# A change to a kernel

A Trainium2 kernel in Tile. Each change is traced through the code before it is run; then its result is given, and at the end why.

## The inputs

From the reference program:

~~~python
D_MODEL = 1024
BATCH = 1
SEQ = 1024
DEPTH = 1
MEM_LEN = 256
MAX_POS_OFFSET = 1024
ML_HEADS = 4
ML_DQK = 128
ML_DV = 256
ML_CHUNK = 64
ML_CONV = 4
DA_HEADS = 8
DA_DHEAD = 64
DA_DV = 2 * DA_DHEAD
Q_BLOCK = 128
ROPE_THETA = 10000.0
XA_HEADS = 4
XA_DHEAD = D_MODEL // XA_HEADS
FFN_HIDDEN = -(-8 * D_MODEL // (3 * 256)) * 256
ALPHA = (2.0 * DEPTH) ** 0.25
BETA = (8.0 * DEPTH) ** -0.25
LN_EPS = 1e-5
ML_QK_W = 2 * ML_HEADS * ML_DQK
ML_V_W = ML_HEADS * ML_DV
ML_O_W = ML_HEADS * ML_DV
ML_IF_W = 2 * ML_HEADS
DA_Q_W = DA_HEADS * 2 * DA_DHEAD
DA_K_W = DA_HEADS * 2 * DA_DHEAD
DA_V_W = DA_HEADS * DA_DV
GATE_W = 2 * D_MODEL
IN_SIZES = (ML_QK_W, ML_V_W, ML_O_W, ML_IF_W, DA_Q_W, DA_K_W, DA_V_W, GATE_W)
IN_DIM = ML_QK_W + ML_V_W + ML_O_W + ML_IF_W + DA_Q_W + DA_K_W + DA_V_W + GATE_W
F_GATE_OFFSET = ML_QK_W + ML_V_W + ML_O_W + ML_HEADS
kernel_name = 'hybrid_mlstm_diffattn_gated_deepnorm'
_first_inputs = setup_inputs
~~~

The reference program's inputs, by name, type and shape:

~~~text
x: float32 [1, 1024, 1024]
mem: float32 [1, 256, 1024]
positions: int32 [1, 1024]
w_in: float32 [1, 1024, 8200]
b_in: float32 [1, 8200]
conv_w: float32 [1, 4, 1024]
conv_b: float32 [1, 1024]
ml_norm_w: float32 [1, 1024]
lam_q1: float32 [1, 64]
lam_k1: float32 [1, 64]
lam_q2: float32 [1, 64]
lam_k2: float32 [1, 64]
da_norm_w: float32 [1, 1024]
w_proj_a: float32 [1, 1024, 1024]
w_proj_b: float32 [1, 1024, 1024]
w_mix_out: float32 [1, 1024, 1024]
ln1_g: float32 [1, 1024]
ln1_b: float32 [1, 1024]
w_xq: float32 [1, 1024, 1024]
w_xk: float32 [1, 1024, 1024]
w_xv: float32 [1, 1024, 1024]
w_xo: float32 [1, 1024, 1024]
ln2_g: float32 [1, 1024]
ln2_b: float32 [1, 1024]
w_ffn_gate: float32 [1, 1024, 2816]
w_ffn_up: float32 [1, 1024, 2816]
w_ffn_down: float32 [1, 2816, 1024]
ln3_g: float32 [1, 1024]
ln3_b: float32 [1, 1024]
~~~

## The kernel

This version passes the check below. Parts that the changes do not touch are left out, as marked.

~~~python
import heapq
import math
from collections import deque
from contextlib import ExitStack
import numpy as np
import concourse.bass as bass
import concourse.tile as tile
from concourse import mybir
from concourse._compat import with_exitstack
F = mybir.dt.float32
R = mybir.dt.float32r
I32 = mybir.dt.int32
AF = mybir.ActivationFunctionType
OP = mybir.AluOpType
AX = mybir.AxisListType
# ... lines 16 to 19 left out
KT = 8
MEM = 256
FT = 22
ALPHA = 2.0 ** 0.25
LAM_INIT = 0.8 - 0.6 * math.exp(-0.3 * 0)
EPS = 1e-5
BIG = 1e30
NEG = -1e30
AHEAD = 200
X_AT = (3, 4, 6, 7, 9, 10, 12, 13)
NROPE = 5
NRAW = 4
AHEAD_T = 80
NG_A = 5
NVO = 2
FILL = (("G", "q0", "P", "G"), ("P", "q1"), ("G", "q2", "P", "G"), ("P", "G"), ("G", "q3", "P", "G"), ("P", "G"),
        ("G", "P", "G"), ("h0", "v0", "h1", "v1", "h2", "v2", "h3", "v3", "Y"))
PUMP_K = 4
PUMP_S = 1
PUMP_T = 2
# ... lines 40 to 45 stand in the diff
    def __init__(self):
        self.queue = deque()
        self.cur = None
        self.done = set()
        self.t = 0
        self.due = []
        self.n = 0
    def add(self, name, gen):
        self.queue.append((name, gen))
    def later(self, quanta, fn):
        heapq.heappush(self.due, (self.t + quanta, self.n, fn))
        self.n += 1
# ... lines 58 to 78 left out
    def drain(self):
        while self.step():
            pass
    def flush(self):
        while self.due:
            heapq.heappop(self.due)[2]()
def bcast(ap, n):
    return bass.AP(tensor=ap.tensor, offset=ap.offset, ap=[[0, 128], [1, n]])
@with_exitstack
def hybrid_layer(ctx: ExitStack, tc: tile.TileContext, a: dict, out: bass.AP):
    nc = tc.nc
    V, S, G, PE = nc.vector, nc.scalar, nc.gpsimd, nc.tensor
    dma = nc.sync.dma_start
    cst = ctx.enter_context(tc.tile_pool(name="cst", bufs=1))
    wp = ctx.enter_context(tc.tile_pool(name="wp", bufs=3))
    xp = ctx.enter_context(tc.tile_pool(name="xp", bufs=4))
    ps = ctx.enter_context(tc.tile_pool(name="ps", bufs=4, space=PSUM))
    dr = ctx.enter_context(tc.tile_pool(name="dr", bufs=1, space=DRAM))
    ctx.enter_context(tc.manual_schedule(engines={mybir.EngineType.PE}))
    W = Weave()
    turn = {"h": 0, "l": 0, "plan": None}
    hi_plan = ["s", "g"]
    lo_plan = ["v", "v", "v", "g"]
    def to_hi(dst, src, eng=None):
        if eng is None:
            eng = hi_plan[turn["h"] % len(hi_plan)]
            turn["h"] += 1
        if eng == "s":
            S.activation(dst, src, AF.Copy)
        elif eng == "g":
            G.tensor_scalar(dst, src, 1.0, 0.0, op0=OP.mult, op1=OP.add)
        else:
            V.tensor_copy(dst, src)
    def to_lo(dst, src, hi, eng=None):
        if eng is None:
            eng = lo_plan[turn["l"] % len(lo_plan)]
            turn["l"] += 1
        (V if eng == "v" else G).tensor_tensor(dst, src, hi.bitcast(F), op=OP.subtract)
    def mm(o, l, r, start=False, stop=False):
        PE.matmul(o, l, r, start=start, stop=stop, skip_group_check=True)
    def mm3(o, l, r, start=False, stop=False):
        mm(o, l[0], r[0], start=start)
        mm(o, l[0], r[1])
        mm(o, l[1], r[0], stop=stop)
    def load_w(src, pool=None):
        with tc.high_priority(offset=AHEAD):
            raw = (pool or wp).tile([128, 1024], F, tag="wraw", name="wraw", bufs=NRAW if pool else 3)
            n = int(np.prod(src.shape[1:]))
            dst = raw[:, :n]
            if len(src.shape) == 3:
                dst = dst.rearrange("p (k c) -> p k c", k=src.shape[1])
            dma(dst, src)
        return raw
    def split_w(src, pool=None):
        n = src.shape[-1]
        eh, el = turn["plan"] or (None, None)
        hi = (pool or wp).tile([128, 512], R, tag="whi", name="whi", bufs=6 if pool else 4)
        lo = (pool or wp).tile([128, 512], R, tag="wlo", name="wlo", bufs=6 if pool else 4)
        with tc.high_priority(offset=AHEAD):
            to_hi(hi[:, :n], src, eh)
            to_lo(lo[:, :n], src, hi[:, :n], el)
        return hi, lo
    def split_all(src, n=1024, pool=None):
        return [split_w(src[:, s:min(s + 512, n)], pool) for s in range(0, n, 512)]
    def cut(pair, c0, c1):
        return pair[0][:, c0:c1], pair[1][:, c0:c1]
    def acc_tile(name="acc"):
        return ps.tile([128, 512], F, tag="acc", name=name, bufs=3)
    def sm_tile(name="sm"):
        return ps.tile([128, 512], F, tag="sm", name=name, bufs=5)
    def g_fm(wsrc, acts, evac, pool=None, w=None):
        w = w or split_all(load_w(wsrc, pool), 1024, pool)
        for j, (ah, al) in enumerate(acts):
            n = ah.shape[-1]
            acc = acc_tile()
            for k in range(KT):
                mm3(acc[:, :n], cut(w[k // 4], (k % 4) * 128, (k % 4) * 128 + 128), (ah[:, k, :], al[:, k, :]),
                    k == 0, k == KT - 1)
                yield
            evac(j, acc)
    def g_tm(wsrc, nk, units, evac):
        w = []
        for g0 in range(0, nk, 4):
            gn = min(4, nk - g0)
            w += split_all(load_w(wsrc[:, g0:g0 + gn, :]), gn * 256)
        for u, ((ah, al), c0) in enumerate(units):
            acc = acc_tile()
            for k in range(nk):
                wk = cut(w[k // 2], (k % 2) * 256, (k % 2) * 256 + 256)
                for i in range(2):
                    c = slice(c0 + i * 128, c0 + i * 128 + 128)
                    mm3(acc[:, i * 256:(i + 1) * 256], (ah[:, k, c], al[:, k, c]), wk,
                        k == 0 and i == 0, k == nk - 1)
                yield
            evac(u, acc)
    def big4(pool, tag, bufs):
        return [(pool.tile([128, 8, 512], R, tag=tag, name="bh", bufs=bufs),
                 pool.tile([128, 8, 512], R, tag=tag, name="bl", bufs=bufs)) for _ in range(2)]
    def load_slab(dst, k, src, pool=None):
        raw = load_w(src, pool)
        for h in range(2):
            hs = slice(h * 512, (h + 1) * 512)
            to_hi(dst[h][0][:, k, :], raw[:, hs])
            to_lo(dst[h][1][:, k, :], raw[:, hs], dst[h][0][:, k, :])
    def both(acts):
        return [(acts[u // 2], (u % 2) * 256) for u in range(4)]
    def half(act):
        return [(act, 0), (act, 256)]
    kv_d = dr.tile([2, 2, 8, 128, 256], F, name="kv_d")
    qk_d = dr.tile([4, 128, 8, 256], F, name="qk_d")
    vo_d = dr.tile([4, 128, 8, 256], F, name="vo_d")
# ... lines 190 to 194 left out
    xT = big4(xp, "big", 4)
    with tc.tile_pool(name="mp", bufs=1, reuse_waits="tile") as mp:
        memr = mp.tile([128, 8, 256], F, name="memr")
        mem = (mp.tile([128, 8, 256], R, name="memh"), mp.tile([128, 8, 256], R, name="meml"))
        def g_kv(i, f):
            def ev(j, acc):
                e = mp.tile([128, 2, 256], R, tag="ev", name="ev", bufs=6)
                to_hi(e[:, 0, :], acc[:, :256], "s")
                to_lo(e[:, 1, :], acc[:, :256], e[:, 0, :], "v")
                dma(kv_d[i, :, f].rearrange("a p c -> p a c"), e.bitcast(F))
            yield from g_fm(a["wxk" if i == 0 else "wxv"][f], [mem], ev, pool=mp, w=first if i + f == 0 else None)
        def g_x(k):
            load_slab(xT, k, a["xT"][:, k, :])
            yield from ()
# ... lines 209 to 214 left out
        with tc.high_priority(offset=AHEAD):
            w0 = mp.tile([128, 1024], F, tag="wraw", name="wraw", bufs=NRAW)
            w0_ = w0.rearrange("p (k c) -> p k c", k=8)
            for k in range(0, 8, 2):
                if k % 4 == 0:
                    dma(w0_[:, k:k + 4, :], a["wxk"][0][:, k:k + 4, :])
                dma(memr[:, k:k + 2, :], a["memT"][:, k:k + 2, :])
        first = []
        for k in range(0, 8, 2):
            if k % 4 == 0:
                turn["plan"] = ("v", "v")
                first.append(split_w(w0[:, k * 128:k * 128 + 512], mp))
                turn["plan"] = None
            with tc.high_priority(offset=AHEAD):
                to_hi(mem[0][:, k:k + 2, :], memr[:, k:k + 2, :], "s")
                to_lo(mem[1][:, k:k + 2, :], memr[:, k:k + 2, :], mem[0][:, k:k + 2, :], "v")
# ... lines 231 to 238 stand in the diff
    epsc = cst.tile([128, 1], F, name="epsc")
    V.memset(epsc, EPS)
    bfm = cst.tile([128, 48], F, name="bfm")
    dma(bfm, a["b_fm"])
    dag = cst.tile([128, 8], F, name="dag")
    dma(dag, a["dag"])
    V.tensor_scalar(dag, dag, 1.0 - LAM_INIT, None, op0=OP.mult)
    invf = cst.tile([128, 2], F, name="invf")
    dma(invf, a["c_inv"])
    pio2 = cst.tile([128, 1], F, name="pio2")
    V.memset(pio2, math.pi / 2)
    nlam = cst.tile([128, 1], F, name="nlam")
    with tc.tile_pool(name="lt", bufs=1, reuse_waits="tile") as lt:
        one_f = lt.tile([128, 128], F, name="one_f")
        V.memset(one_f, 1.0 / 128)
        V.tensor_copy(ones, one_f)
        lamv = lt.tile([128, 4, 64], F, name="lamv")
        dma(lamv, bass.AP(tensor=a["lam"].tensor, offset=a["lam"].offset, ap=[[0, 128], [64, 4], [1, 64]]))
        lsum = lt.tile([128, 2], F, name="lsum")
        lprod = lt.tile([128, 64], F, name="lprod")
        for i in range(2):
            V.tensor_tensor_reduce(lprod, lamv[:, 2 * i, :], lamv[:, 2 * i + 1, :], scale=1.0, scalar=0.0,
                                   op0=OP.mult, op1=OP.add, accum_out=lsum[:, i:i + 1])
        lexp = lt.tile([128, 2], F, name="lexp")
        S.activation(lexp, lsum, AF.Exp)
        V.tensor_tensor(nlam, lexp[:, 1:2], lexp[:, 0:1], op=OP.subtract)
# ... lines 265 to 270 stand in the diff
    with tc.tile_pool(name="ap", bufs=1, reuse_waits="tile") as A:
        ltbig = A.tile([128, 128], F, name="ltbig")
        dma(ltbig, a["c_ltbig"])
        bhalf = A.tile([128, 48], F, name="bhalf")
        V.tensor_scalar(bhalf, bfm, 0.5, None, op0=OP.mult)
        cw = A.tile([128, 32], F, name="cw")
        dma(cw, a["cw"])
        cb = A.tile([128, 8], F, name="cb")
        dma(cb, a["cb"])
        mlg = A.tile([128, 8], F, name="mlg")
        dma(mlg, a["mlg"])
# ... lines 282 to 285 left out
        dma(bv, bcast(a["b_v"], 1024))
        def g_proj_qk(h, which):
            t_ = which * 4 + h
            pad = A.tile([128, 1027], F, tag="pad", name="pad", bufs=2)
            V.memset(pad[:, 0:3], 0.0)
            def ev(j, acc):
                S.activation(pad[:, 3 + j * 512:3 + (j + 1) * 512], acc, AF.Identity, bias=bfm[:, t_:t_ + 1])
            yield from g_fm(a["wfm"][t_], xT, ev)
            y = A.tile([128, 1024], F, tag="y", name="y", bufs=4)
            V.tensor_scalar(y, pad[:, 0:1024], cw[:, t_ * 4:t_ * 4 + 1], cb[:, t_:t_ + 1], op0=OP.mult, op1=OP.add)
            for j in range(1, 4):
                V.scalar_tensor_tensor(y, pad[:, j:j + 1024], cw[:, t_ * 4 + j:t_ * 4 + j + 1], y,
                                       op0=OP.mult, op1=OP.add)
            sc = 0.5 * (128 ** -0.5 if which == 0 else 1.0)
            for j in range(2):
                th = A.tile([128, 512], F, tag="th", name="th", bufs=2)
                yj = y[:, j * 512:(j + 1) * 512]
                S.activation(th, yj, AF.Tanh, scale=0.5)
                G.tensor_scalar(th, th, sc, sc, op0=OP.mult, op1=OP.add)
                V.tensor_tensor(yj, yj, th, op=OP.mult)
            res["qk"[which], h] = y
        def g_first():
            v = A.tile([128, 8, 257], F, tag="v", name="v", bufs=2)
            G.memset(v[:, :, 256:257], 1.0)
            acc = [acc_tile() for _ in range(3)] + [sm_tile() for _ in range(5)]
            for k in range(KT):
                if k % 3 == 0:
                    raw = load_w(a["wv0"][:, k:min(k + 3, KT), :])
                w = split_w(raw[:, (k % 3) * 264:(k % 3) * 264 + 264])
                for i in range(8):
                    xh, xl = xT[i // 4]
                    c = slice((i % 4) * 128, (i % 4) * 128 + 128)
                    mm3(acc[i][:, :264], (xh[:, k, c], xl[:, k, c]), cut(w, 0, 264), k == 0, k == KT - 1)
                    if i % 2 == 1:
                        yield
            for i in range(8):
                V.tensor_tensor(v[:, i, 0:256], acc[i][:, :256], bv[:, 0:256], op=OP.add)
                S.activation(gtok[:, :, i], acc[i][:, 256:264], AF.Copy)
            res["v", 0] = v
        def g_proj_v(h):
            v = A.tile([128, 8, 257], F, tag="v", name="v", bufs=2)
            G.memset(v[:, :, 256:257], 1.0)
            def ev(u, acc):
                V.tensor_tensor(v[:, 2 * u:2 * u + 2, 0:256], acc.rearrange("p (i c) -> p i c", i=2),
                                bv[:, None, h * 256:(h + 1) * 256].to_broadcast([128, 2, 256]), op=OP.add)
            yield from g_tm(a["wvt"][h], KT, both(xT), ev)
            res["v", h] = v
        def g_proj_o(h, d):
            t_ = 8 + h * 2 + d
            og = A.tile([128, 1024], F, tag="og", name="og", bufs=3)
            def ev(j, acc):
                res["act2"] = S.activation(og[:, j * 512:(j + 1) * 512], acc, AF.Tanh, scale=0.5,
                                           bias=bhalf[:, t_:t_ + 1]).ins
            yield from g_fm(a["wfm"][t_], xT, ev)
            G.tensor_scalar(og, og, 0.5, 0.5, op0=OP.mult, op1=OP.add)
            res["o", h, d] = og
        def g_gate(i, pool, tag, bufs):
            def ev(j, acc):
                gt = pool.tile([128, 512], F, tag=tag, name="gt", bufs=bufs)
                S.activation(gt, acc, AF.Identity, bias=bfm[:, 32 + i:33 + i])
                dma(g_d[i][:, j * 512:(j + 1) * 512], gt)
            yield from g_fm(a["wfm"][32 + i], xT, ev)
        def mlstm(h):
# ... lines 349 to 357 left out
            pT = []
            for g in range(2):
                tp = sm_tile()
# ... lines 361 to 363 left out
                for c in range(4):
                    cc = 4 * g + c
                    S.activation(kw[:, cc, :], tp[:, c * 128:(c + 1) * 128], AF.Copy,
                                 scale=tok[:, 32 + h * 8 + cc:33 + h * 8 + cc])
# ... lines 368 to 370 left out
                for c in range(4):
# ... lines 372 to 374 left out
                    res["act"] = S.activation(wT[:, cs], Mb[:, cc, :], AF.Exp, scale=-1.0,
                                              bias=tok[:, h * 8 + cc:h * 8 + cc + 1]).ins
                pt = A.tile([128, 512], F, tag="pT", name="pT", bufs=2)
# ... lines 378 to 399 left out
            st = A.tile([128, 8, 6], F, tag="st", name="st", bufs=2)
            mv = A.tile([128, 8, 2], F, tag="mv", name="mv", bufs=2)
# ... lines 402 to 409 left out
            rs = A.tile([128, 8], F, tag="rs", name="rs", bufs=2)
# ... lines 411 to 419 left out
            for d in range(2):
                for g in range(2):
                    tp = sm_tile()
                    for c in range(4):
                        PE.transpose(tp[:, c * 128:(c + 1) * 128], hn[:, 4 * g + c, d * 128:(d + 1) * 128], ident)
                    hs = A.tile([128, 512], F, tag="wT", name="hs", bufs=2)
# ... lines 426 to 454 left out
        S.activation(sinT, ang, AF.Sin, scale=invf[:, 1:2])
        V.scalar_tensor_tensor(ang, ang, -1.0, ang, op0=OP.mult, op1=OP.max)
        S.activation(cosT, ang, AF.Sin, scale=-1.0, bias=pio2)
# ... lines 458 to 461 left out
        tp = sm_tile("tp")
        for j, g_ in enumerate((gi, gf)):
# ... lines 464 to 469 left out
        S.activation(gy, gy, AF.Exp, scale=-1.0)
        S.activation(gy, gy, AF.Ln, bias=1.0)
        glf = gall[:, 3, :]
        V.scalar_tensor_tensor(glf, gf, 0.0, gy, op0=OP.min, op1=OP.subtract)
# ... lines 474 to 485 left out
        V.tensor_tensor_scan(gb_, glf, gz, 0.0, op0=OP.add, op1=OP.add)
        gM = gall[:, 7, :]
        V.tensor_tensor(gM, gm, gb_, op=OP.subtract)
        gu = gall[:, 8, :]
        V.tensor_tensor(gu, gi, gb_, op=OP.subtract)
        gwi = gall[:, 9, :]
        S.activation(gwi, gM, AF.Exp, scale=-1.0, bias=gmp)
# ... lines 493 to 495 left out
        S.activation(gws, gu, AF.Exp, bias=gnl)
        gem = gall[:, 11, :]
        S.activation(gem, gm, AF.Exp, scale=-1.0)
# ... lines 499 to 502 left out
        dma(decb, bass.AP(tensor=dec_d.tensor, offset=dec_d.offset, ap=[[0, 128], [1, 32]]))
        tok = A.tile([128, 96], F, name="tok")
        W.drain()
        tp = sm_tile()
        for i, t_ in enumerate((gu, gws, gem)):
            PE.transpose(tp[:, i * 32:(i + 1) * 32], t_, ident[:32, :32])
        V.tensor_copy(tok, tp[:, :96])
        for h in range(4):
            W.drain()
# ... lines 512 to 518 left out
        W.drain()
    with tc.tile_pool(name="bp", bufs=1, reuse_waits="tile") as B:
        def g_rope(h, which):
            t_ = 16 + 8 * which + h
            if which == 0:
                dst = [B.tile([128, 1024], R, tag=f"Q{c}", name=f"Q{c}") for c in range(2)]
# ... lines 525 to 529 left out
            def ev(j, acc):
                js = slice(j * 512, (j + 1) * 512)
                raw = B.tile([128, 512], F, tag="rope", name="raw", bufs=NROPE)
                rot = B.tile([128, 512], F, tag="rope", name="rot", bufs=NROPE)
                S.activation(raw, acc, AF.Identity, bias=bfm[:, t_:t_ + 1])
                V.stream_shuffle(rot, raw, [i ^ 16 for i in range(32)])
                V.tensor_tensor(raw, raw, cosT[:, js], op=OP.mult)
                G.tensor_tensor(rot, rot, sinT[:, js], op=OP.mult)
                V.tensor_tensor(raw, raw, rot, op=OP.add)
                to_hi(dst[0][:, js], raw, "g")
                to_hi(dst[1][:, js], raw, "s")
                if which == 0:
                    mv_ = B.tile([128, 512], R, tag="rhl", name="rlo", bufs=1)
                    to_lo(mv_, raw, dst[0][:, js], "v")
                    src = (mv_[0:64], mv_[64:128])
                else:
                    mv_ = B.tile([128, 512], R, tag="rhl", name="rhi", bufs=1)
                    to_hi(mv_, raw, "v")
                    to_lo(klo[:, js], raw, mv_, "v")
                    src = (mv_[0:64], mv_[64:128])
                dma(dst[0][64:128, js].bitcast(F), src[0].bitcast(F))
                dma(dst[1][0:64, js].bitcast(F), src[1].bitcast(F))
            yield from g_fm(a["wfm"][t_], xT, ev)
        def g_vB(pr):
# ... lines 554 to 557 left out
            def ev(u, acc):
                vt = B.tile([128, 2, 256], F, tag="rope", name="vt", bufs=NROPE)
                V.tensor_tensor(vt, acc.rearrange("p (i c) -> p i c", i=2),
                                bvd[:, None, :].to_broadcast([128, 2, 256]), op=OP.add)
                for j in range(2):
                    s_ = vt[:, :, j * 128:(j + 1) * 128]
                    to_hi(vh[j][:, 2 * u:2 * u + 2, :], s_, "s")
                    to_lo(vl[j][:, 2 * u:2 * u + 2, :], s_, vh[j][:, 2 * u:2 * u + 2, :], "v")
# ... lines 566 to 572 left out
        def scores(h, g, qk):
            out_ = []
            for i in (2 * g, 2 * g + 1):
# ... lines 576 to 580 left out
                mx = B.tile([128, 2], F, tag="mx", name="mx", bufs=3)
                su = B.tile([128, 2], F, tag="ssum", name="ssum", bufs=3)
                for c in range(2):
                    run = None
                    for j, (c0, c1) in enumerate(cuts):
                        w = c1 - c0
                        sp = sm_tile("sp")
                        qs, cr = slice(i * 128, (i + 1) * 128), slice(c * 64, c * 64 + 64)
                        mm(sp[:, :w], qk[0][c][:, qs], qk[1][c][:, c0:c1], start=True)
                        mm(sp[:, :w], qk[0][c][cr, qs], qk[2][cr, c0:c1], stop=True)
                        if j < len(cuts) - 1:
                            run = B.tile([128, 1], F, tag="run", name="run", bufs=2)
                            V.tensor_scalar(e[c][:, c0:c1], sp[:, :w], 1.0, None, op0=OP.mult, op1=OP.max,
                                            accum_out=run)
                        else:
                            V.tensor_tensor_reduce(e[c][:, c0:c1], sp[:, :w], cmask[:, 512 - w:512], scale=1.0,
                                                   scalar=NEG if run is None else run, op0=OP.add, op1=OP.max,
                                                   accum_out=mx[:, c:c + 1])
                        yield PUMP_S
                V.tensor_scalar(mx, mx, -0.125, None, op0=OP.mult)
                for c in range(2):
                    S.activation(e[c][:, :n], e[c][:, :n], AF.Exp, scale=0.125, bias=mx[:, c:c + 1],
                                 accum_out=su[:, c:c + 1])
# ... lines 604 to 609 left out
        def values(h, g):
# ... lines 611 to 623 left out
            for kp in range(g + 1):
                tp = sm_tile("tp")
# ... lines 626 to 650 left out
            of = B.tile([128, 256], F, tag="of", name="of", bufs=1)
# ... lines 652 to 698 left out
        def attention():
            for h in range(8):
# ... lines 701 to 709 left out
                for g in range(4):
                    yield from scores(h, g, qk)
                    if g > 0:
                        yield from values(h, g - 1)
                yield from values(h, 3)
        def g_load(part):
            if part == 0:
                res["hT"] = big4(xp, "big", 4)
            hT = res["hT"]
            ks = slice(2 * part, 2 * part + 2)
# ... lines 720 to 723 left out
            yield from ()
# ... lines 725 to 727 left out
        def gate(i, pool, tag):
            gt = pool.tile([128, 1024], F, tag=tag, name="gt", bufs=2)
            dma(gt, g_d[i])
            S.activation(gt, gt, AF.Tanh, scale=0.5)
            G.tensor_scalar(gt, gt, 0.5, 0.5, op0=OP.mult, op1=OP.add)
            return gt
        def g_ya(f):
            gt = gate(f, rp, "tab")
            def ev(j, acc):
                V.tensor_tensor(gt[:, j * 512:(j + 1) * 512], acc, gt[:, j * 512:(j + 1) * 512], op=OP.mult)
            yield from g_fm(a["wpa"][f], res["hT"], ev)
            dma(g_d[f], gt)
        def add_fill(nm, h):
            if nm == "G":
                W.add("g", g_gate(next(gates), B, "rope", NROPE))
            elif nm == "P":
                addB(h + 1)
            elif nm[0] == "h":
                W.add("hT", g_load(int(nm[1])))
            elif nm == "Y":
                add_ya()
            elif nm[0] == "q":
# ... lines 750 to 753 left out
        add_fill("G", 0)
        W.drain()
# ... lines 756 to 758 left out
        W.flush()
    with tc.tile_pool(name="mrg", bufs=1, reuse_waits="tile") as Mg:
        oT = big4(Mg, "oT", 4)
        for k in range(KT):
            load_slab(oT, k, oT_d[k], Mg)
        W.drain()
        rope_stack.close()
        def g_yb(f, mix):
# ... lines 767 to 769 left out
            def ev(j, acc):
                js = slice(j * 512, (j + 1) * 512)
                V.tensor_tensor(gt[:, js], acc, gt[:, js], op=OP.mult)
                V.tensor_tensor(gt[:, js], gt[:, js], ma[:, js], op=OP.add)
                to_hi(mix[j][0][:, f, :], gt[:, js], "s")
                to_lo(mix[j][1][:, f, :], gt[:, js], mix[j][0][:, f, :], "v")
            yield from g_fm(a["wpb"][f], oT, ev)
        mix = big4(xp, "big", 4)
        for f in range(8):
            W.add(f"yb{f}", g_yb(f, mix))
        W.drain()
    zp = ctx.enter_context(tc.tile_pool(name="zp", bufs=1, reuse_waits="tile"))
# ... lines 782 to 948 stand in the diff
def tm_blocks(w, c):
    k, n = w.shape
    return np.ascontiguousarray(w.reshape(k // 128, 128, n // c, c).transpose(2, 1, 0, 3))
def cols(v):
    return np.ascontiguousarray(v.reshape(-1, 128).T)
def rotary_order():
    p = np.arange(64)
    q, r = p // 32, p % 32
    one = np.where(r < 16, 16 * q + r, 32 + 16 * q + r - 16)
    return (64 * np.arange(32)[:, None] + one[None, :]).reshape(-1)
def lay_out(i):
    w = np.asarray(i["w_in"])[0]
    b = np.asarray(i["b_in"])[0]
    x = np.asarray(i["x"])[0]
    mem = np.asarray(i["mem"])[0]
    r = {}
    r["xT"] = np.ascontiguousarray(x.T.reshape(8, 128, 1024).transpose(1, 0, 2))
    r["x"] = np.ascontiguousarray(x)
    r["memT"] = np.ascontiguousarray(mem.T.reshape(8, 128, 256).transpose(1, 0, 2))
    r["pos"] = np.ascontiguousarray(np.asarray(i["positions"])[0])
# ... lines 969 to 971 left out
    r["wvt"] = tm_blocks(np.concatenate([w[:, 1024:2048], w[:, 5128:6152]], 1), 256)
    r["b_v"] = np.concatenate([b[1024:2048], b[5128:6152]])
    r["wv0"] = tm_blocks(np.concatenate([w[:, 1024:1280], w[:, 3072:3080]], 1), 264)[0]
    r["b_if"] = np.ascontiguousarray(np.repeat(b[3072:3080].reshape(2, 4), 8, axis=1).T)
    cw = np.asarray(i["conv_w"])[0]
    r["cw"] = np.ascontiguousarray(cw.reshape(4, 8, 128).transpose(2, 1, 0).reshape(128, 32))
    r["cb"] = cols(np.asarray(i["conv_b"])[0])
    r["mlg"] = cols(np.asarray(i["ml_norm_w"])[0])
    r["dag"] = cols(np.asarray(i["da_norm_w"])[0])
    r["lam"] = np.stack([np.asarray(i[n])[0] for n in ("lam_q1", "lam_k1", "lam_q2", "lam_k2")])
    r["wpa"] = fm_blocks(np.asarray(i["w_proj_a"])[0])
    r["wpb"] = fm_blocks(np.asarray(i["w_proj_b"])[0])
    r["wmix"] = tm_blocks(np.asarray(i["w_mix_out"])[0], 256)
    r["wxqT"] = np.ascontiguousarray(np.asarray(i["w_xq"])[0].T).reshape(8, 128, 1024)
    r["wxk"] = fm_blocks(np.asarray(i["w_xk"])[0])
    r["wxv"] = fm_blocks(np.asarray(i["w_xv"])[0])
# ... lines 988 to 994 stand in the diff
    r["c_ltbig"] = np.where(p > t, np.float32(BIG), np.float32(0))
    r["c_cmask"] = np.concatenate([np.zeros((128, 384), np.float32),
                                   np.where(t > p, np.float32(NEG), np.float32(0))], 1)
    inv = (10000.0 ** (-np.arange(32, dtype=np.float64) / 32)).astype(np.float32)
    c = rotary_order()[:128] % 64
    r["c_inv"] = np.stack([inv[c % 32], np.where(c < 32, -1.0, 1.0).astype(np.float32)], 1)
    return r
def kernel(**inputs):
    import concourse.bacc as _bacc
    import concourse.tile as _tile
    from concourse.bass_utils import run_bass_kernel_spmd as _run
# ... lines 1006 to 1015 left out
    return r.results[0]["out_0_dram"].reshape(1, T, D)
~~~

## The check

Each version is built for the chip and then run in the instruction-level simulator with its race detector on. The run must end, and the outputs must be finite and agree with the reference within bounds. A version can fail by a data race, a semaphore race, a deadlock, NaN or inf, wrong values, a read of memory that it has not written, or a refusal by the build. The simulator fills memory that was never written with NaN and refuses most reads of bytes that still belong to an earlier tile. Tile gives a tile its slot at its first write; tiles of one tag take their slots in the order in which the code first writes them, while other ready work may be reordered; a deadlock over slots is found when the kernel is built.

## Change 1, to the kernel above

~~~diff
--- before.py
+++ after.py
@@ -40,6 +40,7 @@
 PUMP_O = 2
 LAG_O = 5
 LAG_LN = 14
+NT = 7
 LAG_SM = 10
 AHEAD_S = 100
 class Weave:
@@ -231,8 +232,6 @@
         W.drain()
     ident = cst.tile([128, 128], F, name="ident")
     dma(ident, a["c_ident"])
-    cmask = cst.tile([128, 512], F, name="cmask")
-    dma(cmask, a["c_cmask"])
     ones = cst.tile([128, 128], R, name="ones")
     mhalf = cst.tile([128, 8], F, name="mhalf")
     V.memset(mhalf, -0.5)
@@ -265,6 +264,8 @@
         V.tensor_scalar(nlam, nlam, -LAM_INIT, None, op0=OP.add)
     rope_stack = ExitStack()
     rp = rope_stack.enter_context(tc.tile_pool(name="rp", bufs=1, side="right", reuse_waits="tile"))
+    cmask = rp.tile([128, 512], F, name="cmask")
+    dma(cmask, a["c_cmask"])
     cosT = rp.tile([128, 1024], F, tag="tab", name="cosT", bufs=2)
     sinT = rp.tile([128, 1024], F, tag="tab", name="sinT", bufs=2)
     res = {}
@@ -782,167 +783,251 @@
     z = [zp.tile([128, 1024], F, name=f"z{i}") for i in range(8)]
     for i in range(8):
         dma(z[i], a["x"][i * 128:(i + 1) * 128, :])
-    with tc.tile_pool(name="lp", bufs=1, reuse_waits="tile") as L:
-        def ln_rows(n):
-            g_ = L.tile([128, 1024], F, tag="lng", name="lng", bufs=1)
-            b_ = L.tile([128, 1024], F, tag="lnb", name="lnb", bufs=1)
-            dma(g_, bcast(a["ln"][2 * n], 1024))
-            dma(b_, bcast(a["ln"][2 * n + 1], 1024))
-            return g_, b_
-        def layer_norm(zt, gb):
-            st = L.tile([128, 2, 6], F, tag="lst", name="lst", bufs=2)
-            mv = L.tile([128, 2], F, tag="lmv", name="lmv", bufs=2)
-            for j in range(2):
-                V.bn_stats(st[:, j, :], zt[:, j * 512:(j + 1) * 512])
-            V.bn_aggr(mv, st.rearrange("p a b -> p (a b)"))
-            rs = L.tile([128, 1], F, tag="lrs", name="lrs", bufs=2)
-            V.tensor_scalar(rs, mv[:, 1:2], EPS, None, op0=OP.add)
-            G.tensor_tensor(rs, rs, mhalf[:, 0:1], op=OP.pow)
-            V.scalar_tensor_tensor(zt, zt, mv[:, 0:1], gb[0], op0=OP.subtract, op1=OP.mult)
-            V.scalar_tensor_tensor(zt, zt, rs, gb[1], op0=OP.mult, op1=OP.add)
-        def to_feature(i, dst):
-            zt = z[i]
-            c = slice((i % 4) * 128, (i % 4) * 128 + 128)
+    X = ctx.enter_context(tc.tile_pool(name="xq", bufs=1, side="right", reuse_waits="tile"))
+    def temp(name):
+        return X.tile([128, 512], F, tag="t", name=name, bufs=NT)
+    l_stack = ExitStack()
+    L = l_stack.enter_context(tc.tile_pool(name="lp", bufs=1, reuse_waits="tile"))
+    def ln_rows(n):
+        g_ = L.tile([128, 1024], F, tag="lng", name="lng", bufs=1)
+        b_ = L.tile([128, 1024], F, tag="lnb", name="lnb", bufs=1)
+        dma(g_, bcast(a["ln"][2 * n], 1024))
+        dma(b_, bcast(a["ln"][2 * n + 1], 1024))
+        return g_, b_
+    def layer_norm(zt, gb):
+        st = zp.tile([128, 2, 6], F, tag="lst", name="lst", bufs=2)
+        mv = zp.tile([128, 2], F, tag="lmv", name="lmv", bufs=2)
+        for j in range(2):
+            V.bn_stats(st[:, j, :], zt[:, j * 512:(j + 1) * 512])
+        V.bn_aggr(mv, st.rearrange("p a b -> p (a b)"))
+        rs = zp.tile([128, 1], F, tag="lrs", name="lrs", bufs=2)
+        V.tensor_scalar(rs, mv[:, 1:2], EPS, None, op0=OP.add)
+        G.tensor_tensor(rs, rs, mhalf[:, 0:1], op=OP.pow)
+        V.scalar_tensor_tensor(zt, zt, mv[:, 0:1], gb[0], op0=OP.subtract, op1=OP.mult)
+        V.scalar_tensor_tensor(zt, zt, rs, gb[1], op0=OP.mult, op1=OP.add)
+    def to_feature(i, dst):
+        zt = z[i]
+        c = slice((i % 4) * 128, (i % 4) * 128 + 128)
+        for g in range(2):
+            tp = sm_tile("tp")
+            for k in range(4):
+                PE.transpose(tp[:, k * 128:(k + 1) * 128], zt[:, (4 * g + k) * 128:(4 * g + k + 1) * 128], ident)
+            t3 = tp.rearrange("p (k c) -> p k c", k=4)
+            to_hi(dst[0][:, 4 * g:4 * g + 4, c], t3, "s")
+            to_lo(dst[1][:, 4 * g:4 * g + 4, c], t3, dst[0][:, 4 * g:4 * g + 4, c], "v")
+    def pair(pool, tag, name, bufs):
+        return (pool.tile([128, 8, 512], R, tag=tag, name=name + "h", bufs=bufs),
+                pool.tile([128, 8, 512], R, tag=tag, name=name + "l", bufs=bufs))
+    def g_add(wsrc, act, h, b, gb, dst=None):
+        def ev(u, acc):
+            for i in range(2):
+                ti = 4 * h + 2 * u + i
+                zs = z[ti][:, b * 256:(b + 1) * 256]
+                V.scalar_tensor_tensor(zs, zs, ALPHA, acc[:, i * 256:(i + 1) * 256], op0=OP.mult, op1=OP.add)
+                if b == 3:
+                    layer_norm(z[ti], gb)
+                    if dst:
+                        W.later(LAG_LN + 8 * i, lambda ti=ti: to_feature(ti, dst))
+                    elif i:
+                        W.later(LAG_LN + 8, lambda: to_blocks(h, u))
+        yield from g_tm(wsrc, KT, half(act), ev)
+    gb1 = ln_rows(0)
+    x1 = [pair(L, "lbig", "xa", 2), None]
+    for b in range(4):
+        W.add(f"mix0{b}", g_add(a["wmix"][b], mix[0], 0, b, gb1, x1[0]))
+    W.drain()
+    x1[1] = pair(xp, "big", "xa", 4)
+    for b in range(4):
+        W.add(f"mix1{b}", g_add(a["wmix"][b], mix[1], 1, b, gb1, x1[1]))
+    W.drain()
+    def g_sc(hh, h, x_, dst):
+        def ev(u, acc):
+            with tc.high_priority(offset=AHEAD_S):
+                mx = zp.tile([128, 2], F, tag="xmx", name="xmx", bufs=4)
+                V.tensor_reduce(mx, acc.rearrange("p (i c) -> p i c", i=2), axis=AX.X, op=OP.max)
+                V.tensor_scalar(mx, mx, -0.0625, None, op0=OP.mult)
+                e = temp("xe").rearrange("p (i c) -> p i c", i=2)
+                su = zp.tile([128, 2], F, tag="xsu", name="xsu", bufs=4)
+                for i in range(2):
+                    S.activation(e[:, i, :], acc[:, i * 256:(i + 1) * 256], AF.Exp, scale=0.0625,
+                                 bias=mx[:, i:i + 1], accum_out=su[:, i:i + 1])
+                V.reciprocal(su, su)
+                for i in range(2):
+                    V.tensor_scalar(e[:, i, :], e[:, i, :], su[:, i:i + 1], None, op0=OP.mult)
+            def tr():
+                tp = sm_tile("tp")
+                for j in range(2):
+                    for i in range(2):
+                        PE.transpose(tp[:, j * 256 + i * 128:j * 256 + (i + 1) * 128],
+                                     e[:, i, j * 128:(j + 1) * 128], ident)
+                t3 = tp.rearrange("p (k c) -> p k c", k=2)
+                c = slice(u * 256, u * 256 + 256)
+                to_hi(dst[0][:, 2 * hh:2 * hh + 2, c], t3, "s")
+                to_lo(dst[1][:, 2 * hh:2 * hh + 2, c], t3, dst[0][:, 2 * hh:2 * hh + 2, c], "v")
+            W.later(LAG_SM, tr)
+        yield from g_tm(qk_d[hh], KT, half(x_), ev)
+    pT = [pair(xp, "big", "pt", 4), None]
+    for hh in range(4):
+        W.add(f"s0{hh}", g_sc(hh, 0, x1[0], pT[0]))
+    W.drain()
+    pT[1] = pair(L, "lbig", "pt", 2)
+    for hh in range(4):
+        W.add(f"s1{hh}", g_sc(hh, 1, x1[1], pT[1]))
+    W.drain()
+    def blocks(pool):
+        r = []
+        for i in range(2):
+            big = xp.tile([128, 8, 512], R, tag="big", name="xb", bufs=4).rearrange("p a b -> p (a b)")
+            big = big.rearrange("p (n k c) -> p n k c", n=4, k=4)
+            ext = pool.tile([128, 3, 4, 256], R, tag=f"ext{i}", name="xe")
+            r.append([big[:, n] for n in range(4)] + [ext[:, n] for n in range(3)])
+        return r
+    x2 = [blocks(X), None]
+    def to_blocks(h, p):
+        tps = []
+        for t in range(2):
+            zt = z[4 * h + 2 * p + t]
             for g in range(2):
                 tp = sm_tile("tp")
                 for k in range(4):
                     PE.transpose(tp[:, k * 128:(k + 1) * 128], zt[:, (4 * g + k) * 128:(4 * g + k + 1) * 128], ident)
-                t3 = tp.rearrange("p (k c) -> p k c", k=4)
-                to_hi(dst[0][:, 4 * g:4 * g + 4, c], t3, "s")
-                to_lo(dst[1][:, 4 * g:4 * g + 4, c], t3, dst[0][:, 4 * g:4 * g + 4, c], "v")
-        def pair(pool, tag, name, bufs):
-            return (pool.tile([128, 8, 512], R, tag=tag, name=name + "h", bufs=bufs),
-                    pool.tile([128, 8, 512], R, tag=tag, name=name + "l", bufs=bufs))
-        def g_add(wsrc, act, h, b, gb, dst):
-            def ev(u, acc):
-                for i in range(2):
-                    ti = 4 * h + 2 * u + i
-                    zs = z[ti][:, b * 256:(b + 1) * 256]
-                    V.scalar_tensor_tensor(zs, zs, ALPHA, acc[:, i * 256:(i + 1) * 256], op0=OP.mult, op1=OP.add)
-                    if b == 3:
-                        layer_norm(z[ti], gb)
-                        W.later(LAG_LN + 8 * i, lambda ti=ti: to_feature(ti, dst))
-            yield from g_tm(wsrc, KT, half(act), ev)
-        gb1 = ln_rows(0)
-        x1 = [pair(L, "lbig", "xa", 2), None]
-        for b in range(4):
-            W.add(f"mix0{b}", g_add(a["wmix"][b], mix[0], 0, b, gb1, x1[0]))
-        W.drain()
-        x1[1] = pair(xp, "big", "xa", 4)
-        for b in range(4):
-            W.add(f"mix1{b}", g_add(a["wmix"][b], mix[1], 1, b, gb1, x1[1]))
-        W.drain()
-        with tc.tile_pool(name="cp", bufs=1, reuse_waits="tile") as Cx:
-            def g_sc(hh, h, x_, dst):
-                def ev(u, acc):
-                    with tc.high_priority(offset=AHEAD_S):
-                        mx = Cx.tile([128, 2], F, tag="xmx", name="xmx", bufs=4)
-                        V.tensor_reduce(mx, acc.rearrange("p (i c) -> p i c", i=2), axis=AX.X, op=OP.max)
-                        V.tensor_scalar(mx, mx, -0.0625, None, op0=OP.mult)
-                        e = Cx.tile([128, 2, 256], F, tag="xe", name="xe", bufs=4)
-                        su = Cx.tile([128, 2], F, tag="xsu", name="xsu", bufs=4)
-                        for i in range(2):
-                            S.activation(e[:, i, :], acc[:, i * 256:(i + 1) * 256], AF.Exp, scale=0.0625,
-                                         bias=mx[:, i:i + 1], accum_out=su[:, i:i + 1])
-                        V.reciprocal(su, su)
-                        for i in range(2):
-                            V.tensor_scalar(e[:, i, :], e[:, i, :], su[:, i:i + 1], None, op0=OP.mult)
-                    def tr():
-                        tp = sm_tile("tp")
-                        for j in range(2):
-                            for i in range(2):
-                                PE.transpose(tp[:, j * 256 + i * 128:j * 256 + (i + 1) * 128],
-                                             e[:, i, j * 128:(j + 1) * 128], ident)
-                        t3 = tp.rearrange("p (k c) -> p k c", k=2)
-                        c = slice(u * 256, u * 256 + 256)
-                        to_hi(dst[0][:, 2 * hh:2 * hh + 2, c], t3, "s")
-                        to_lo(dst[1][:, 2 * hh:2 * hh + 2, c], t3, dst[0][:, 2 * hh:2 * hh + 2, c], "v")
-                    W.later(LAG_SM, tr)
-                yield from g_tm(qk_d[hh], KT, half(x_), ev)
-            pT = [pair(xp, "big", "pt", 4), None]
-            for hh in range(4):
-                W.add(f"s0{hh}", g_sc(hh, 0, x1[0], pT[0]))
-            W.drain()
-            pT[1] = pair(L, "lbig", "pt", 2)
-            for hh in range(4):
-                W.add(f"s1{hh}", g_sc(hh, 1, x1[1], pT[1]))
-            W.drain()
-            gb2 = ln_rows(1)
-            x2 = [pair(xp, "big", "xb", 4), None]
-            for b in range(4):
-                W.add(f"o0{b}", g_add(vo_d[b], pT[0], 0, b, gb2, x2[0]))
-            W.drain()
-            x2[1] = pair(xp, "big", "xb", 4)
-            for b in range(4):
-                W.add(f"o1{b}", g_add(vo_d[b], pT[1], 1, b, gb2, x2[1]))
-            W.drain()
-        gb3 = ln_rows(2)
-        with tc.tile_pool(name="fp", bufs=1, reuse_waits="tile") as Fp:
-            def g_hid(f, hid, j, halves):
-                sg = [Fp.tile([128, 512], F, tag="sg", name="sg", bufs=3) for _ in halves]
-                acts = [x2[h] for h in halves]
-                def evg(n, acc):
-                    S.activation(sg[n], acc, AF.Silu)
-                def evu(n, acc):
-                    V.tensor_tensor(sg[n], sg[n], acc, op=OP.mult)
-                    hs = slice(halves[n] * 512, (halves[n] + 1) * 512)
-                    to_hi(hid[0][:, j, hs], sg[n], "g")
-                    to_lo(hid[1][:, j, hs], sg[n], hid[0][:, j, hs], "v")
-                yield from g_fm(a["wg"][f], acts, evg)
-                yield from g_fm(a["wu"][f], acts, evu)
-            def g_down(q, f0, nf, halves, first):
-                def ev(u, acc):
-                    for i in range(2):
-                        zs = z[2 * u + i][:, q * 256:(q + 1) * 256]
-                        V.scalar_tensor_tensor(zs, zs, ALPHA if first else 1.0, acc[:, i * 256:(i + 1) * 256],
-                                               op0=OP.mult, op1=OP.add)
-                yield from g_tm(a["wd"][q][:, f0:f0 + nf, :], nf, both(halves), ev)
-            def g_last(f0, nf, halves):
-                wt = pair(L, "lbig", "wd", 2)
-                for q in range(4):
-                    raw = load_w(a["wd"][q][:, f0:f0 + nf, :]).rearrange("p (k c) -> p k c", k=4)
-                    for k in range(nf):
-                        ds = wt[0].rearrange("p a b -> p (a b)")[:, k * 1024 + q * 256:k * 1024 + (q + 1) * 256]
-                        dl = wt[1].rearrange("p a b -> p (a b)")[:, k * 1024 + q * 256:k * 1024 + (q + 1) * 256]
-                        to_hi(ds, raw[:, k, :])
-                        to_lo(dl, raw[:, k, :], ds)
-                for i in range(8):
-                    ah, al = halves[i // 4]
-                    c = slice((i % 4) * 128, (i % 4) * 128 + 128)
-                    for b in range(2):
-                        acc = acc_tile()
-                        for k in range(nf):
-                            mm3(acc, (ah[:, k, c], al[:, k, c]),
-                                (wt[0][:, 2 * k + b, :], wt[1][:, 2 * k + b, :]), k == 0, k == nf - 1)
-                            yield
-                        zs = z[i][:, b * 512:(b + 1) * 512]
-                        V.tensor_tensor(zs, zs, acc, op=OP.add)
-                    layer_norm(z[i], gb3)
-                    for b in range(2):
-                        dma(out[i * 128:(i + 1) * 128, b * 512:(b + 1) * 512], z[i][:, b * 512:(b + 1) * 512])
-            chunks = [(0, 4), (4, 4), (8, 4), (12, 3), (15, 3), (18, 4)]
-            for ci, (f0, nf) in enumerate(chunks):
-                if ci % 2 == 0:
-                    hid = tuple(t_.rearrange("p a b -> p (a b)").rearrange("p (j t) -> p j t", j=4)
-                                for t_ in pair(L, "lbig", "fh", 2))
-                else:
-                    hid = (Fp.tile([128, 4, 1024], R, tag="fh", name="fh"),
-                           Fp.tile([128, 4, 1024], R, tag="fl", name="fl"))
-                if ci == 0:
-                    plan = [(0, [0]), (1, [0]), (0, [1]), (1, [1]), (2, [0, 1]), (3, [0, 1])]
-                else:
-                    plan = [(j, [0, 1]) for j in range(nf)]
-                for j, hv in plan:
-                    W.add("hid", g_hid(f0 + j, hid, j, hv))
-                W.drain()
-                halves = [(hid[0][:, :, h * 512:(h + 1) * 512], hid[1][:, :, h * 512:(h + 1) * 512]) for h in range(2)]
-                if ci < len(chunks) - 1:
-                    for q in range(4):
-                        W.add("down", g_down(q, f0, nf, halves, ci == 0))
-                else:
-                    W.add("last", g_last(f0, nf, halves))
-                W.drain()
-            W.flush()
+                tps.append(tp)
+        b11, b21, b12, b22 = tps
+        c = slice(p * 128, p * 128 + 128)
+        def put(n, src, ehi, elo):
+            s3 = src.rearrange("p (k c) -> p k c", k=4)
+            to_hi(x2[h][0][n][:, :, c], s3, ehi)
+            to_lo(x2[h][1][n][:, :, c], s3, x2[h][0][n][:, :, c], elo)
+        t1, t2, t3, t4 = (temp(f"t{i}") for i in range(4))
+        put(0, b11, "s", "v")
+        V.tensor_copy(t4, b12)
+        V.tensor_tensor(t1, t4, b11, op=OP.subtract)
+        V.tensor_tensor(t3, b22, t4, op=OP.subtract)
+        V.tensor_tensor(t2, b22, t1, op=OP.subtract)
+        V.tensor_tensor(t4, b21, t2, op=OP.subtract)
+        put(1, b21, "s", "v")
+        put(2, b22, "s", "v")
+        put(4, t2, "s", "g")
+        put(5, t3, "s", "g")
+        put(3, t1, "s", "g")
+        put(6, t4, "s", "g")
+    gb2 = ln_rows(1)
+    for b in range(4):
+        W.add(f"o0{b}", g_add(vo_d[b], pT[0], 0, b, gb2))
+    W.drain()
+    for b in range(4):
+        W.add(f"o1{b}", g_add(vo_d[b], pT[1], 1, b, gb2))
+    W.drain()
+    l_stack.close()
+    Fp = ctx.enter_context(tc.tile_pool(name="fp", bufs=1, reuse_waits="tile"))
+    x2[1] = blocks(Fp)
+    hid = (Fp.tile([128, 2, 1024], R, name="hidh"), Fp.tile([128, 2, 1024], R, name="hidl"))
+    def tt(dst, x_, y_, op, eng=None):
+        (eng or V).tensor_tensor(dst, x_, y_, op=op)
+    def g_seven(wsrc, q, halves, evac, tiles):
+        raw = [load_w(wsrc[2 * q + i]) for i in range(2)]
+        a11, a12, a21, a22 = (r[:, s:s + 512] for r in raw for s in (0, 512))
+        with tc.high_priority(offset=AHEAD):
+            s1 = Fp.tile([128, 512], F, tag="s1", name="s1", bufs=1)
+            tt(s1, a21, a22, OP.add)
+            tt(a21, a11, a21, OP.subtract)
+            w = {0: split_w(a11)}
+            tt(a11, s1, a11, OP.subtract)
+            w[4] = split_w(a11)
+            w[1] = split_w(a12)
+            tt(a12, a12, a11, OP.subtract)
+            w[5] = split_w(a21)
+            w[3] = split_w(s1)
+            w[6] = split_w(a22)
+            w[2] = split_w(a12)
+        n = 256 * len(halves)
+        def prod(bank, b, start=False, stop=False):
+            for k in range(4):
+                for i, h in enumerate(halves):
+                    mm3(bank[:, i * 256:(i + 1) * 256], cut(w[b], k * 128, k * 128 + 128),
+                        (x2[h][0][b][:, k, :], x2[h][1][b][:, k, :]), start and k + i == 0, stop and k == 3)
+                if k % 2 == 1 or len(halves) == 2:
+                    yield
+        u1, u2, u3 = (t[:, :n] for t in tiles)
+        xa, xb, xc = acc_tile("xa"), acc_tile("xb"), acc_tile("xc")
+        pa, pb, pc = xa[:, :n], xb[:, :n], xc[:, :n]
+        yield from prod(xa, 0, True)
+        S.activation(u1, pa, AF.Copy)
+        yield from prod(xb, 4, True)
+        tt(u2, pb, u1, OP.add)
+        yield from prod(xa, 1, stop=True)
+        evac(0, 0, pa)
+        yield from prod(xb, 5)
+        tt(u3, pb, u1, OP.add)
+        yield from prod(xc, 3, True)
+        tt(u3, pc, u3, OP.add)
+        evac(1, 1, u3)
+        yield from prod(xb, 6, stop=True)
+        tt(u1, pb, u1, OP.add)
+        evac(1, 0, u1)
+        yield from prod(xc, 2, stop=True)
+        tt(u2, pc, u2, OP.add)
+        evac(0, 1, u2)
+    sg = {}
+    def g_gate_up(q, halves, up):
+        n = 256 * len(halves)
+        tiles = [temp(f"u{i}") for i in range(3)]
+        if not up:
+            sg[0, 0], sg[1, 0], sg[0, 1], sg[1, 1] = temp("sg"), *tiles
+        def ev(f, t, src):
+            st = sg[f, t][:, :n]
+            if not up:
+                S.activation(st, src, AF.Silu)
+                return
+            tt(st, st, src, OP.mult)
+            s3 = st.rearrange("p (q r) -> p q r", r=128)
+            qs = slice(2 * halves[0], 2 * halves[-1] + 2)
+            d = [x_[:, f, :].rearrange("p (q t r) -> p q t r", t=2, r=128)[:, qs, t, :] for x_ in hid]
+            to_hi(d[0], s3, "g")
+            to_lo(d[1], s3, d[0], "v")
+        yield from g_seven(a["wu" if up else "wg"], q, halves, ev, tiles)
+    def down_w(q):
+        raw = [load_w(a["wd"][2 * q + f]) for f in range(2)]
+        return [[split_w(raw[f][:, b * 512:(b + 1) * 512]) for f in range(2)] for b in range(2)]
+    def down(w, i, b):
+        acc = acc_tile()
+        c = slice(i * 128, i * 128 + 128)
+        for f in range(2):
+            mm3(acc, (hid[0][:, f, c], hid[1][:, f, c]), w[b][f], f == 0, f == 1)
+            yield
+        return acc
+    def g_down(q):
+        w = down_w(q)
+        for b in range(2):
+            for i in range(8):
+                acc = yield from down(w, i, b)
+                zs = z[i][:, b * 512:(b + 1) * 512]
+                V.scalar_tensor_tensor(zs, zs, ALPHA if q == 0 else 1.0, acc, op0=OP.mult, op1=OP.add)
+    def g_last(q):
+        w = down_w(q)
+        gb = X.tile([128, 2, 1024], F, tag="ext0", name="ln3")
+        for j in range(2):
+            dma(gb[:, j, :], bcast(a["ln"][4 + j], 1024))
+        for i in range(8):
+            for b in range(2):
+                acc = yield from down(w, i, b)
+                zs = z[i][:, b * 512:(b + 1) * 512]
+                tt(zs, zs, acc, OP.add)
+            layer_norm(z[i], (gb[:, 0, :], gb[:, 1, :]))
+            for b in range(2):
+                dma(out[i * 128:(i + 1) * 128, b * 512:(b + 1) * 512], z[i][:, b * 512:(b + 1) * 512])
+    NQ = FT // 2
+    W.add("g", g_gate_up(0, [0], False))
+    W.add("u", g_gate_up(0, [0], True))
+    W.add("g", g_gate_up(0, [1], False))
+    W.add("u", g_gate_up(0, [1], True))
+    for q in range(1, NQ):
+        W.add("g", g_gate_up(q, [0, 1], False))
+        W.add("d", g_down(q - 1))
+        W.add("u", g_gate_up(q, [0, 1], True))
+    W.add("last", g_last(NQ - 1))
+    W.drain()
+    W.flush()
 def fm_blocks(w):
     k, n = w.shape
     return np.ascontiguousarray(w.reshape(k // 128, 128, n // 128, 128).transpose(2, 1, 0, 3))
@@ -988,7 +1073,7 @@
     r["wxo"] = np.asarray(i["w_xo"])[0].reshape(8, 128, 1024)
     r["wg"] = fm_blocks(np.asarray(i["w_ffn_gate"])[0])
     r["wu"] = fm_blocks(np.asarray(i["w_ffn_up"])[0])
-    r["wd"] = tm_blocks(np.asarray(i["w_ffn_down"])[0], 256)
+    r["wd"] = np.asarray(i["w_ffn_down"])[0].reshape(FT, 128, 1024)
     r["ln"] = np.stack([np.asarray(i[n])[0] for n in ("ln1_g", "ln1_b", "ln2_g", "ln2_b", "ln3_g", "ln3_b")])
     p, t = np.arange(128)[:, None], np.arange(128)[None, :]
     r["c_ident"] = np.eye(128, dtype=np.float32)
~~~

### Trace

1. Hunks in order. (a) `NT = 7`, the slot count of a new tag. (b, c) `cmask` moves from `cst` to `rp`. (d) The tail is rewritten: pool `xq` with tag "t" (`temp`, [128,512] fp32, 7 slots); `layer_norm` scratch in `zp`; `g_add` takes an optional `dst`; `to_blocks` writes seven operand blocks per half into `x2`; `g_seven` runs seven block products in `acc` banks; `g_gate_up`, `g_down` and `g_last` share one queue. (e) `wd` becomes [FT,128,1024].

2. `cmask`: its printed reader is `scores`, in the attention phase. `rope_stack.close()` comes after the drains that follow attention, and the DMA writes the tile before any reader. Closed by `dma(cmask, a["c_cmask"])`.

3. Are the seven products the right algebra? `s1 = a21+a22`, then `a21 := a11-a21`, `a11 := s1-a11`, `a12 := a12-a11`. On the other side t1 = b12-b11, t3 = b22-b12, t2 = b22-t1, t4 = b21-t2. Bank xa holds a11·b11, then adds a12·b21: this is C11. Bank xb holds w4·t2, giving u2 = P1+P6; it then adds w5·t3, giving u3, and then w6·t4, giving C21, with the sign carried by b21-t2. Bank xc holds s1·t1, then adds w2·b22; with u2 that is C12, and u3 plus xc is C22. All four evacuations agree. `tps` arrive as (t0,g0), (t0,g1), (t1,g0), (t1,g1), matching `b11, b21, b12, b22`.

4. Weight slots: seven `split_w` calls against 4 `whi`/`wlo` slots. They are written in the order 0,4,1,5,3,6,2, and the products run in that same order, so each slot frees in order. The in-place updates of `a11`, `a21`, `a12` come after the splits or sums that need the old values, and Tile tracks those. Closed by `yield from prod(xc, 2, stop=True)` being last.

5. Accumulation flags: each bank has one start, at k=0 and i=0. The Trainium skill's PSUM page says the first matmul clears the bits of the whole bank, and the second half's first write then overwrites. Mid-group reads are allowed by the hardware when synchronised, and here every matmul goes through `mm`, which passes `skip_group_check=True`. One PSUM tensor per vector instruction: `tt(u2, pb, u1)` is PSUM plus SBUF; `V.tensor_tensor(t1, t4, b11)` uses `t4`, copied first; `t3`, `t2` and `t4` likewise have one. GpSimd puts read t-tiles in SBUF. All legal.

6. `to_blocks` takes four `sm` banks out of five, and every one is evacuated by S and V. A fifth remains. No stall there by itself.

7. Tag "t": who holds slots, and when? A gate takes four: sg, u0, u1, u2, which become `sg[0,0], sg[1,0], sg[0,1], sg[1,1]` and live until the up pass consumes each. The up pass takes three more: 4+3 = 7. In steady state this fits exactly, and the next gate's first write waits only on earlier vector and GpSimd work.

8. What else uses the tag during FFN block 0? `W.later(LAG_LN + 8, lambda: to_blocks(h, u))` delays the conversion by 22 quanta, and it needs four temps. For h=1, `evac(0)` of the last `o1` generator occurs after 8 yields; call that time a. It is due at a+22. `evac(1)` is at a+8, due at a+30. The drain ends there without a flush, so both run inside the first gate and up passes. The body of `step` is left out; `later` reads `self.t + quanta`, taken as one count per yield.

9. With one half, `prod` yields twice, so a `g_seven` is 14 yields. The first gate covers a+8 to a+22 and the first up covers a+22 to a+36.

10. `to_blocks(1,0)` at about a+22: four gate temps are live. The first writes are t4, t1, t3 (seven held), then t2 must wait. Can something free? `put(5, t3, "s", "g")` does not depend on t2, and S and GpSimd work may be reordered ahead of `put(4, t2, ...)`. So t3 is released and t2 takes its slot. This one gets through, and its temps are then freed.

11. `to_blocks(1,1)` at about a+30, after eight yields of up. Products 0, 4, 1 and 5 have been issued. `u1` was written after two yields, `u2` after four, and `evac(0,0)` after six, which frees `sg[0,0]`. `tt(u3, pb, u1, OP.add)` comes only at the ninth resume, so after the conversion in code order. Held: `sg[1,0]`, `sg[0,1]`, `sg[1,1]`, u1, u2, which is five.

12. The conversion writes t4 (six), t1 (seven), and then `V.tensor_tensor(t3, b22, t4, ...)` needs an eighth slot. Who could release one? t1 is read by `V.tensor_tensor(t2, b22, t1, ...)`, and t2 is behind t3 in the tag and has no slot either. t4 is read by t3 and rewritten from t2. So none of the conversion's own tiles can go.

13. Can the up pass release one? `sg[1,1]` is consumed by `evac(1,1, u3)`, but u3 is unwritten and its first write is behind t3 and t2; even out of order it has no slot. u1 and `sg[1,0]` go at `evac(1,0)`, which needs product 6 in xb. That product adds to xb after `tt(u3, pb, u1)` has read it, and that read is the blocked instruction. u2 and `sg[0,1]` go last, after product 2 on PE, whose order is the written one under `manual_schedule`. The circle is complete: t3 waits on up, and up's u3 waits on a slot.

14. How sensitive is this to the hidden counting? If the call fell a few yields earlier, with u1 and u2 already written, `evac(0,0)` would still free only one slot and five would again be held. If it fell one resume later, u3 would be written first; product 3 and `evac(1,1)` could then free two and the jam would dissolve. The margin on that side is one quantum. A check that runs due work when `due <= t`, before or after the resume, lands in the jam.

15. Remaining places. `down`: `wd` rows [128,1024] match `raw[f][:, b*512:...]`, and `hid` [128,2,1024] is rewritten per q with tracked hazards. `g_last` writes `gb` under tag `ext0` of `xq`, shared with x2[0]'s ext, whose last readers are the earlier up pass on PE; it frees in time. `gb` is loaded before `layer_norm`. Space in the two sides cannot be totalled from the printed lines.

16. Weighing: algebra, operands and flags hold. The fault is the seven-slot tag when the second delayed conversion lands inside the first up pass before u3. Its only uncertainty is the unseen body of `step`. The forecast is a slot deadlock, found when the kernel is built.

Verdict before the run: it deadlocks (chance of passing: 22 in 100).

### Result

The version deadlocked.

~~~text
DeadlockException: Deadlock detected!
Tile ln3_22480 (needed by I-22481, InstDMACopy from kernel.py::1010) is waiting for a slot of tag 'ext0' of pool 'xq' (bufs=1); all of that tag's slots are held by xe_14645.
Tile wraw_16330 (needed by I-16331, InstDMACopy from kernel.py::131) is waiting for a slot of tag 'wraw' (without tag= or offset=, a tile's tag is its name) of pool 'wp' (bufs=3); all of that tag's slots are held by wraw_16191, wraw_16193, wraw_16328.
Tile whi_16207 (needed by I-16209, InstActivation from kernel.py::108) is waiting for a slot of tag 'whi' (without tag= or offset=, a tile's tag is its name) of pool 'wp' (bufs=4); all of that tag's slots are held by whi_16031, whi_16035, whi_16198, whi_16203.
Tile t2_16117 (needed by I-16123, InstTensorTensor from kernel.py::905) is waiting for a slot of tag 't' of pool 'xq' (bufs=7); all of that tag's slots are held by t0_16115, t3_16118, u0_15818, u0_15999, u1_15819, u1_16000, u2_15820.
If the tiles on a line above must be live at the same time, raise bufs= for their tag or give some of them another tag.
  line 1098, in kernel: with _tile.TileContext(nc) as tc:
~~~

## Trying a fix

Steps 11 to 13 found this fault: the message's t2_16117 is `t3`; t0_16115 and t3_16118 are `t1` and `t4`; u0_15818, u1_15819, u2_15820 are the three live `sg`; u0_15999 and u1_16000 are the up pass's. The conversions must run before the first gate.

~~~diff
--- before.py
+++ after.py
@@ -922,4 +922,5 @@
     Fp = ctx.enter_context(tc.tile_pool(name="fp", bufs=1, reuse_waits="tile"))
     x2[1] = blocks(Fp)
+    W.flush()
     hid = (Fp.tile([128, 2, 1024], R, name="hidh"), Fp.tile([128, 2, 1024], R, name="hidl"))
     def tt(dst, x_, y_, op, eng=None):
~~~

The flush runs both pending conversions once `x2[1]` exists. Each needs four temps and waits only on earlier work, so the first gate and up passes get their 4 + 3 slots. `NT` stays 7, which spares 2 KiB in a nearly full SBUF. The ext0, wraw and whi lines look like consequences. Left is a hidden fault in the new feed-forward code. Chance of passing: 83 in 100.

The patched version passed the check.

The run confirms that with both conversions issued ahead of the first gate the deadlock is gone, and the ext0, wraw and whi waits with it; the patched version was not run on a chip. The patch cures the fault but adds more order than needed: it puts the 32 transposes of the two conversions ahead of the first gate's matmuls in the written order of PE. "must run before the first gate" is false: a tag of their own for the four `temp` tiles in `to_blocks` would also break the circle. "nearly full SBUF" is a guess.

## Why change 1 failed

The deciding rule is the stated one of the tool: tiles of one tag get their slots at their first writes, in code order, so a later tile of the tag cannot go ahead of a blocked one. Before the change the delayed call into the feed-forward part was `to_feature`, which takes no temporary tile, and the tags `xe` and `sg` were separate, so delayed work could not stand between a pass and its slots.

On a chip. The build stops while the instructions are being ordered, so no program exists and nothing reaches a chip.

The trace in hindsight. The forecast was right, and steps 11 to 13 decided it. Recounted: 7 products of 2 yields make 14; the second conversion is due at a+30, eight yields into an up pass that starts at a+22. Step 7 overcounts the need: `sg[0, 0]` is released by `evac(0, 0, pa)` ahead of the first write of `u3`, as step 11 says, so by the code a gate and its up pass need six slots and not seven; the runs did not test that, and the verdict does not rest on it. Steps 8, 9 and 14 rested on the left-out body of `step`. The ids support them: after u1_16000 the setup, four products of 12 matmuls, 4 `tp` tiles and 16 transposes lead to about t0_16115, so the jammed call is likely `to_blocks(1,1)`. Step 10 holds: the message lists no wait of the first conversion. Step 15 named no second fault, and the patched version showed none in the check.

To carry over. When delayed work shares a slot tag with a generator it can interrupt, count the tiles held at the interruption point and check whether any holder can be released without a tile whose first write comes later in that tag.
